# A change to a kernel

A Trainium2 kernel in Tile. Each change is traced through the code before it is run; then its result is given, and at the end why.

## The inputs

From the reference program:

~~~python
D_MODEL = 1024
BATCH = 1
SEQ = 2048
DEPTH = 2
DEC_BATCH = 1
DEC_SEQ = 64
PAST_LEN = 256
CHUNK = 64
HEAD_DIM = 64
N_HEADS_A = 16
N_KV_A = 2
WINDOW_A = 128
PAST_CHUNKS_A = WINDOW_A // CHUNK
N_HEADS_B = 16
PAST_CHUNKS_B = 8
REL_CLIP_B = 128
T5_BUCKETS = 32
T5_MAX_DIST = 128
WIDTH_A = N_HEADS_A * HEAD_DIM
WIDTH_B = N_HEADS_B * HEAD_DIM
IN_A = 2 * WIDTH_A + 2 * N_KV_A * HEAD_DIM
IN_B = 2 * WIDTH_B + 2 * N_HEADS_B * HEAD_DIM
EPS = 1e-6
NEG_INF = -1e30
kernel_name = 'hybrid_streaming_swa_sink_chunkband_step'
_drawn_inputs = setup_inputs
def setup_inputs(seed: int = 0) -> dict:
    key = jax.random.key(seed)
    ks = jax.random.split(key, 20)
    f32 = jnp.float32
    la = min(WINDOW_A, PAST_LEN)
    lb = min(PAST_CHUNKS_B * CHUNK, PAST_LEN)
    nrm = lambda k, shape, s=1.0: (jax.random.normal(k, shape, f32) * s).astype(f32)
    return {
        'x_prompt': nrm(ks[0], (BATCH, SEQ, D_MODEL)),
        'x_sample': nrm(ks[1], (DEC_BATCH, DEC_SEQ, D_MODEL)),
        'cache_k_a': nrm(ks[2], (DEC_BATCH, la, N_KV_A, HEAD_DIM)),
        'cache_v_a': nrm(ks[3], (DEC_BATCH, la, N_KV_A, HEAD_DIM)),
        'cache_k_b': nrm(ks[4], (DEC_BATCH, lb, N_HEADS_B, HEAD_DIM)),
        'cache_v_b': nrm(ks[5], (DEC_BATCH, lb, N_HEADS_B, HEAD_DIM)),
        't5_table': nrm(ks[6], (T5_BUCKETS, N_HEADS_A), 0.3),
        'norm_a': 1.0 + nrm(ks[7], (D_MODEL,), 0.02),
        'w_in_a': nrm(ks[8], (D_MODEL, IN_A), D_MODEL ** -0.5),
        'q_norm_a': 1.0 + nrm(ks[9], (HEAD_DIM,), 0.02),
        'k_norm_a': 1.0 + nrm(ks[10], (HEAD_DIM,), 0.02),
        'sinks_a': nrm(ks[11], (N_HEADS_A,), 0.5),
        'w_out_a': nrm(ks[12], (WIDTH_A, D_MODEL), WIDTH_A ** -0.5),
        'norm_b': 1.0 + nrm(ks[13], (D_MODEL,), 0.02),
        'w_in_b': nrm(ks[14], (D_MODEL, IN_B), D_MODEL ** -0.5),
        'q_norm_b': 1.0 + nrm(ks[15], (HEAD_DIM,), 0.02),
        'k_norm_b': 1.0 + nrm(ks[16], (HEAD_DIM,), 0.02),
        'rel_bias_b': nrm(ks[17], (N_HEADS_B, 2 * REL_CLIP_B + 1), 0.3),
        'w_out_b': nrm(ks[18], (WIDTH_B, D_MODEL), WIDTH_B ** -0.5),
    }
def setup_inputs(seed=0):
    import zlib
    import numpy as np
    out = dict(_drawn_inputs(seed))
    spreads = {}
    factors = {'t5_table': 2.804,
     'norm_a': 2.834,
     'q_norm_a': 8.0,
     'sinks_a': 64.0,
     'norm_b': 2.726,
     'q_norm_b': 8.0,
     'rel_bias_b': 4.377}
    for name, (base, spread) in spreads.items():
        noise = np.random.default_rng([zlib.crc32(name.encode()), seed]).standard_normal(out[name].shape)
        drawn = base * np.exp(spread * noise) if base else spread * noise
        out[name] = __import__('jax').numpy.asarray(drawn.astype(out[name].dtype))
    for name, factor in factors.items():
        out[name] = (out[name] * factor).astype(out[name].dtype)
    return out
~~~

## The kernel

This version passes the check below. Parts that the changes do not touch are left out, as marked.

~~~python
import math
from contextlib import ExitStack
import concourse.bass as bass
import concourse.tile as tile
from concourse import mybir
from concourse.masks import make_identity
from concourse._compat import with_exitstack
F32 = mybir.dt.float32
F32R = mybir.dt.float32r
AF = mybir.ActivationFunctionType
ALU = mybir.AluOpType
AX = mybir.AxisListType
P = 128
D = 1024
KC = 8
SEQ = 2048
TS = 64
TOK = SEQ + TS
UT = 256
NU = SEQ // UT
NT = SEQ // P
NO = 8
OT = TOK // NO
HD = 64
CA = 128
CB = 256
EPS = 1e-6
BIG = 1e30
VL = 383
WB = 3
XB = 3
XN = 7
EARLY = 3
MORE = 4.7
WN = 13
AVG_A = 5.02
AL, AP_ = 0.7, 4
BL, BP_ = 1.8, 4
FR = 0.6
KEEP = [1, 1] + [0] * (NU - 1)
PACE_B = 2.45
PACE_S = 2.9
QY = 1
QS = 0
NS = 4
@with_exitstack
def hybrid_encoder_kernel(
    ctx: ExitStack,
    tc: tile.TileContext,
    x0: bass.AP,
    x0_rows: bass.AP,
    w_kv_a: bass.AP,
    w_qg_a: bass.AP,
    w_o_a: bass.AP,
    w_in_b: bass.AP,
    w_o_b: bass.AP,
    norms: bass.AP,
    qk_gain: bass.AP,
    k_gain_row: bass.AP,
    sinks: bass.AP,
    t5_table: bass.AP,
    t5_onehot: bass.AP,
    rel_rev: bass.AP,
    ckt_a: bass.AP,
    cv_a: bass.AP,
    ckt_b: bass.AP,
    cv_b: bass.AP,
    ck_a_rows: bass.AP,
    ck_b_rows: bass.AP,
    y: bass.AP,
    ka_p: bass.AP,
    va_p: bass.AP,
    kb_p: bass.AP,
    vb_p: bass.AP,
    ka_s: bass.AP,
    va_s: bass.AP,
    kb_s: bass.AP,
    vb_s: bass.AP,
):
    nc = tc.nc
    cp = ctx.enter_context(tc.tile_pool(name="cp", bufs=1))
    sb = ctx.enter_context(tc.tile_pool(name="sb", bufs=2))
    pp = ctx.enter_context(tc.tile_pool(name="pp", bufs=2, space=bass.MemoryType.PSUM))
    dr = ctx.enter_context(tc.tile_pool(name="dr", bufs=1, space=bass.MemoryType.DRAM))
    uid = [0]
    def const(shape, name, dt=F32):
        return cp.tile(shape, dt, tag=name, name=name)
    def t(tag, shape, bufs=2, dt=F32):
        uid[0] += 1
        return sb.tile(shape, dt, tag=tag, name=f"{tag}_{uid[0]}", bufs=bufs)
    def psum(tag, cols, bufs, pool=None):
        uid[0] += 1
        return (pool or pp).tile([P, cols], F32, tag=tag, name=f"{tag}_{uid[0]}", bufs=bufs)
# ... lines 94 to 114 left out
    held = {}
    def constants():
        load(qkg, qk_gain)
        load(sink, sinks.partition_broadcast(P))
        load(tab[:32], t5_table)
        held["oh"] = oh = t("row", [P, VL], 2)
        load(oh[:32, :VL], t5_onehot)
        load(kgr, k_gain_row.partition_broadcast(P))
        nc.vector.tensor_scalar(qsc, qkg[:, 0:2], -1.0, 1.0, op0=ALU.mult, op1=ALU.mult)
        nc.vector.tensor_scalar(ksc, qkg[:, 2:4], HD ** 0.5, 1.0, op0=ALU.mult, op1=ALU.mult)
        nc.vector.tensor_scalar(nsink, sink, -1.0, 1.0, op0=ALU.mult, op1=ALU.mult)
        nc.vector.tensor_scalar(kgr, kgr, HD ** 0.5, 1.0, op0=ALU.mult, op1=ALU.mult)
    vec = dr.tile([2, 16, VL], F32, tag="vec", name="vec")
    skew = dr.tile([2, 16, P, VL], F32, tag="skew", name="skew")
    def behind(x, anchor):
        tc.add_manual_dep(
            x, anchor.name,
            mybir.DependencyInfo(mybir.DependencyClass.NoSync, mybir.DependencyReason.DATA),
            reason="order",
        )
    def bias_vectors_a():
        oh = held["oh"]
        ps = psum("tp", 512, 1)
        nc.tensor.matmul(ps[:16, :VL], tab[:32, :16], oh[:32, :VL], start=True, stop=True)
        held["va"] = va = t("row", [P, VL], 2)
        nc.vector.tensor_scalar(va[:16, :VL], ps[:16, :VL], -1.0, 1.0, op0=ALU.mult, op1=ALU.mult)
    def bias_vectors_b():
        held["vb"] = vb = t("res", [P, 2 * OT], 2)
        vr = t("res", [P, 2 * OT], 2)
        load(vr[:16, :257], rel_rev)
        nc.vector.memset(vb[:16, 0:127], 0.0)
        nc.vector.tensor_scalar(
            vb[:16, 127:383], vr[:16, 0:256], vr[:16, 0:1], -1.0, op0=ALU.subtract, op1=ALU.mult
        )
    def keep(layer):
        store(vec[layer], held[("va", "vb")[layer]][:16, :VL])
    def spread(layer, q):
        for h in range(4 * q, 4 * q + 4):
            row = t("row", [P, VL], 2)
            ld = load(row, vec[layer, h].partition_broadcast(P))
            st = store(skew[layer, h], row)
            if layer or q:
                behind(ld.ins, held["last"])
                behind(st.ins, held["last"])
    BT = const([P, 3 * 640], "BT")
# ... lines 160 to 189 left out
    def copy_caches(i):
        dst, src, n = (
            (ka_s, ck_a_rows[0], 64), (va_s, ck_a_rows[1], 64),
            (kb_s, ck_b_rows[0], 192), (vb_s, ck_b_rows[1], 192),
        )[i]
        behind(store(dst[0:n, :], src[64 : 64 + n, :]).ins, held["last"])
# ... lines 196 to 198 left out
    og = [dr.tile([P, KC, TOK], F32, tag=n, name=n) for n in ("oga", "ogb")]
    x1 = dr.tile([P, KC, TOK], F32, tag="x1", name="x1")
    xs = [dr.tile([P, 2 * KC * TOK], F32, tag=n, name=n) for n in ("xsa", "xsb")]
    class Item:
        pass
    class Background:
        def __init__(self):
            self.queue, self.anchors, self.cost, self.lazy = [], {}, 0.0, False
        def put(self, cost, fn, urgent=False, lazy=False):
            it = Item()
            it.fn, it.cost, it.urgent = fn, cost, urgent
            if urgent:
                self.queue.insert(sum(q.urgent for q in self.queue), it)
            else:
                self.queue.append(it)
            self.cost += cost
            if not (self.lazy or lazy):
                self.run(it)
            return it
        def anchor(self, *instructions):
            for r in instructions:
                self.anchors[r.ins.engine] = r.ins
        def run(self, it):
            if it.fn is None:
                return
            fn, it.fn = it.fn, None
            self.queue.remove(it)
            self.cost -= it.cost
            traced = nc.cur_bb.bb.instructions
            start = len(traced)
            fn()
            for x in traced[start:]:
                a = self.anchors.get(x.engine)
                if a is not None and self.lazy:
                    tc.add_manual_dep(
                        x, a.name,
                        mybir.DependencyInfo(mybir.DependencyClass.NoSync, mybir.DependencyReason.DATA),
                        reason="background",
                    )
        def drain(self, budget):
            while self.queue and budget > 0:
                budget -= self.queue[0].cost
                self.run(self.queue[0])
        def share(self, least, parts):
            self.drain(max(least, self.cost / parts))
    bg = Background()
    def load_weights(g, *specs):
        chunks, raws = [], []
        for src, C in specs:
            J = 512 // C
# ... lines 249 to 251 left out
        def fetch():
            c = len(raws)
            if c < len(chunks):
                src, C, J, _ = chunks[c]
                if spare and c % 2 and c > WB:
                    raw = t("p", [P, 640], 3)[:, :512]
                else:
                    raw = t("wraw", [P, 512], WB)
                rv = raw.rearrange("p (k c) -> p k c", k=J)
                held["w"] = load(rv, src).ins
                raws.append(rv)
        def split(i, w):
            def fn():
# ... lines 265 to 267 left out
                w.l = wl = t("wl", [P, J, C], WN, F32R)
                if g is None:
                    nc.scalar.copy(wh, rv)
                    nc.vector.tensor_tensor(wl, rv, wh.bitcast(F32), op=ALU.subtract)
# ... lines 272 to 282 left out
            return fn
        ws, todo = [], []
        for i, (_, C, J, k0) in enumerate(chunks):
            if k0 == 0:
                ws.append([])
            w = Item()
            todo.append((i, w))
            for j in range(J):
                ws[-1].append((w, j))
        def emit(m=len(chunks)):
            while len(raws) < min(WB + spare, len(chunks)):
                fetch()
            for _ in range(min(m, len(todo))):
                i, w = todo.pop(0)
                w.item = bg.put(0.66, split(i, w), lazy=filler.n > 0)
        return ws, fetch, emit
    def weights_of(w, k):
        wt, j = w[k]
        bg.run(wt.item)
        return wt.h[:, j, :], wt.l[:, j, :]
    def parts_of(xx, T, joint):
        if joint:
            return xx[:, : 4 * T].rearrange("p (k s) -> p k s", k=2), None
        v = xx[:, : 4 * T].rearrange("p (e k s) -> p e k s", e=2, k=2)
        return v[:, 0], v[:, 1]
    def load_act(src, o, T, squares=False, joint=False, lead=None, cache=None, cached=False):
# ... lines 309 to 311 left out
        def kept(c):
            return cache[:, o * 2 * KC + 4 * c * T : o * 2 * KC + 4 * (c + 1) * T]
# ... lines 314 to 319 left out
        def fetch():
            c = len(raws)
            if c < 4:
                raw = t("xraw", [P, 2 * OT], XB)
                rv = raw[:, : 2 * T].rearrange("p (k s) -> p k s", k=2)
                held["last"] = load(rv, src[:, 2 * c : 2 * c + 2, o : o + T]).ins
                raws.append(rv)
        def split(c):
            def fn():
                if len(raws) <= c:
                    bg.run(x.squares[c - XB])
                rv = raws[c]
                xx = t("xx", [P, 4 * OT], XN, F32R)
# ... lines 333 to 339 left out
                x.parts.append(parts)
                if cache is not None:
                    store(kept(c), xx[:, : 4 * T].bitcast(F32))
                if not squares:
                    fetch()
            return fn
        def square(c):
            def fn():
                s2 = t("res", [P, 2 * OT], 2)[:, : 2 * T].rearrange("p (k s) -> p k s", k=2)
                sq = nc.scalar.activation(s2, raws[c], AF.Square)
                if lead is not None and c > 0:
                    behind(sq.ins, held["wh"])
                part = t("sqr", [P, 2 * T if joint else T], 2)
# ... lines 353 to 355 left out
                else:
                    x.sum.append(part)
                if joint and c == 3:
                    nc.vector.tensor_copy(x.sum[0][:, T:], x.sum[0][:, :T])
                fetch()
            return fn
        for _ in range(XB):
            fetch()
            if lead is not None:
                lead()
        for c in range(4):
            x.items.append(bg.put(0.52, split(c), lazy=lead is not None and c == 3))
            if squares:
                x.squares.append(bg.put(0.7, square(c), lazy=lead is not None and c > 0))
        return x
    rr = [const([P, NT + 1], f"rms{l}") for l in range(2)]
    def token_scales(layer, unit, x, ps):
        for q, q2 in zip(x.items, x.squares):
            bg.run(q)
            bg.run(q2)
        part = x.sum[0]
        _, T, tiles = unit
        for i, (tt, t0, n) in enumerate(tiles):
            nc.tensor.matmul(ps[:, 2 * i : 2 * i + 2], part[:, i * P : (i + 1) * P], ones, start=True, stop=True)
        v = t("ms", [P, 4])
        w = len(tiles)
# ... lines 382 to 391 left out
    def row_scales(unit):
        _, T, tiles = unit
        w = len(tiles)
        tt = tiles[0][0]
        acc = t("ms", [P, 4])
        for i, (_, t0, n) in enumerate(tiles):
            r0 = (tt + i) * P
            for h in range(2):
# ... lines 400 to 458 left out
    def head_norm(n, src):
        H = src.shape[1] // HD
        f = []
        def squares():
            sq = t("sq", [P, 256], 2)
            f.append(t("f", [P, 4], 3))
            fv = f[0][:n, :H]
            for h in range(H):
                c = slice(h * HD, (h + 1) * HD)
                nc.vector.tensor_tensor_reduce(
                    out=sq[:n, c], in0=src[:, c], in1=src[:, c], op0=ALU.mult, op1=ALU.add,
                    scale=1.0, scalar=HD * EPS, accum_out=fv[:, h : h + 1],
                )
            nc.gpsimd.tensor_tensor(fv, fv, mhalf[:n, :H], op=ALU.pow)
        def scale():
            fv = f[0][:n, :H]
            sv = src.rearrange("p (h d) -> p h d", d=HD)
            nc.vector.tensor_tensor(sv, sv, fv.unsqueeze(2).to_broadcast([n, H, HD]), op=ALU.mult)
        return [bg.put(0.15 * H, squares, True), bg.put(0.1 * H, scale, True)]
    def gate(n, g):
        def fn():
            W = g.shape[1]
            e = t("sq", [P, 256], 2)
            nc.scalar.activation(e[:n, :W], g, AF.Tanh, scale=0.5)
            nc.vector.scalar_tensor_tensor(g, e[:n, :W], 1.0, g, op0=ALU.add, op1=ALU.mult)
        return [bg.put(0.3, fn)]
    def split_v(n, src, vt):
        sv = src.rearrange("p (h d) -> p h d", d=HD)
        nc.scalar.copy(vt[:n, :, 0:HD], sv)
        nc.gpsimd.tensor_tensor(vt[:n, :, HD:P], sv, vt[:n, :, 0:HD].bitcast(F32), op=ALU.subtract)
    def store_kv(layer, n, kn, v, kdst, vdst):
        def fn():
            ko = t("ko", [P, 2 * HD], 1)
            nc.gpsimd.tensor_tensor(ko[:n], kn, kgr[:n, layer, :], op=ALU.mult)
            store(kdst, ko[:n])
            store(vdst, v)
        return bg.put(0.1, fn)
    KA = const([P, SEQ], "KA", F32R)
    KB = const([P, SEQ], "KB", F32R)
    VT = const([P, NT, 2, P], "VT", F32R)
    KSA = const([P, CB + TS], "KSA", F32R)
    KSB = const([P, CB + TS], "KSB", F32R)
    VS = const([P, 3, 2, P], "VS", F32R)
    def split_to(dst_hi, dst_lo, src, scale=None):
        if scale is None:
            a = nc.scalar.copy(dst_hi, src)
            b = nc.vector.tensor_tensor(dst_lo, src, dst_hi.bitcast(F32), op=ALU.subtract)
        else:
            a = nc.scalar.activation(dst_hi, src, AF.Identity, scale=scale)
            b = nc.vector.scalar_tensor_tensor(
                dst_lo, src, scale, dst_hi.bitcast(F32), op0=ALU.mult, op1=ALU.subtract
            )
        return a, b
    def load_cache(ktsrc, vsrc, C, both):
        st = t("res", [P, 2 * OT], 2)
# ... lines 514 to 527 left out
    def transpose(out, in_):
        n = in_.shape[0]
        nc.tensor.transpose(out, in_, ident[:n, :n])
    halves = [slice(0, 64), slice(64, 128)]
    Q2 = [const([P, 512], f"q2_{i}", F32R) for i in range(2)]
    turn = [0]
    def zero(x):
        nc.gpsimd.memset(x.bitcast(F32), 0.0)
    for q in Q2:
        zero(q[64:128])
    def low_queries():
        turn[0] += 1
        return Q2[turn[0] % 2]
    class Filler:
        def __init__(self):
            self.jobs, self.n, self.gen, self.done, self.total = [], -1, None, 0.0, 0.0
            self.attending = False
        def add(self, prefetch, weights, gen, early=True):
            j = Item()
            j.prefetch, j.weights, j.gen, j.early = prefetch, weights, gen, early
            self.jobs.append(j)
        def step(self):
            if self.gen is None:
                self.n += 1
# ... lines 552 to 575 left out
            return True
        def to(self, mark):
            while self.done < mark - 0.01 and self.step():
                pass
    filler = Filler()
    finished = {}
    def layer_a():
        items = []
        st = Item()
        st.w, st.x, st.bias, st.emit = {}, {}, {}, {}
        def add_unit(qd, place, unit):
# ... lines 587 to 593 left out
            def prefetch():
                lead = None
                if qd == 0 and u == 0:
                    (st.wkv, st.w[0]), lead, st.emit[0] = load_weights(0, (w_kv_a, 256), (w_qg_a[0], 512))
                cache = None if qd < KEEP[u] else xs[0]
                sums = qd == 0 and u < 2
                if qd == 0 and u > 1:
                    row_scales(unit)
                st.x[qd, u] = x = load_act(x0, u * UT, T, sums, T == TS, lead, cache, qd > KEEP[u])
                if qd == 0 and u == 0:
                    constants()
                return x
            def weights(*m):
                if qd not in st.emit:
                    (st.w[qd],), _, st.emit[qd] = load_weights(0, (w_qg_a[qd], 512))
                st.emit[qd](*m)
                if qd == 0:
                    for q in st.x[0, 0].squares:
                        bg.run(q)
            def take_kv(it, ps):
                tt, t0, n = it.tile
                last = u == NU
                it.kv = pr = evacuate(0, tt, n, ps, 256, 0)
                kn, v = pr[:n, 0:128], pr[:n, 128:256]
                split_v(n, v, VS[:, 1] if last else VT[:, tt])
                it.knorm = head_norm(n, kn)
                if last:
                    it.knorm.append(store_kv(0, n, kn, v, ka_s[64:128, :], va_s[64:128, :]))
                elif tt == NT - 1:
                    it.knorm.append(store_kv(0, n, kn, v, ka_p, va_p))
            def take_qg(it, ps):
                tt, t0, n = it.tile
                it.pr, it.gate = evacuate(0, tt, n, ps, 512, 256)
                it.todo += head_norm(n, it.pr[:n, 0:256]) + gate(n, it.gate[:n])
                it.ready = True
            def both(gens):
                left, c = list(gens), [0.0] * len(gens)
                while left:
                    for g in list(left):
                        try:
                            yield next(g)
                        except StopIteration as e:
                            c[left.index(g)] = e.value
                            left.remove(g)
                return c
            def first():
                xc = st.x.pop((qd, u))
                pk = [psum("o", 512, 1), psum_a("sa", 512, 4)]
                kvs, qgs = [[], []], [[], []]
# ... lines 643 to 645 left out
                yield 2 * 3 * 256 / 2400
                for i, c in enumerate(both([project(it.tile, xc, st.w[qd], 512, o) for it, o in zip(mine, qgs)])):
                    if i == 7:
                        token_scales(0, unit, xc, psum("tp", 512, 1))
# ... lines 650 to 657 left out
            def gen():
                xc = st.x.pop((qd, u))
                heads_up = qd == 0 and unit is order[-1]
                if heads_up:
                    for it in mine:
# ... lines 663 to 666 left out
                for it in mine:
                    if qd == 0 and not heads_up:
                        out = []
                        c = yield from project(it.tile, xc, st.wkv, 256, out)
# ... lines 671 to 674 left out
                    take_qg(it, out[0])
                    if it is mine[-1]:
                        if qd == 0 and 1 <= place <= 3:
                            spread(0, place)
                        if qd == 2 and place == 0:
                            bias_vectors_b()
                            keep(1)
                        if qd == 2 and 1 <= place <= 4:
                            spread(1, place - 1)
                        if qd == 3 and 1 <= place <= 4:
                            copy_caches(place - 1)
                    yield c
            for it in mine:
                filler.total += 8 * (2 if it.tile[2] < P else 3) * (512 if qd else 768) / 2400
                it.mark = filler.total
            if qd == 0 and u == 0:
                mine[0].mark = filler.total
            if qd == 0 and unit is order[-1]:
                mine[0].mark += 8 * 3 * 256 / 2400
            filler.add(prefetch, weights if place == 0 else None, first if qd == 0 and u == 0 else gen, qd > 1)
        for qd in range(4):
            for place, unit in enumerate(order[2:5] + order[:2] + order[5:] if qd == 1 else order):
                add_unit(qd, place, unit)
        def keys(it):
            for q in it.knorm:
                bg.run(q)
            tt, t0, n = it.tile
            tp = psum_a("sa", 512, 4)[:, :n]
# ... lines 703 to 706 left out
            else:
                kd = [a[:, tt * P : (tt + 1) * P] for a in (KA, KB)]
            for kk, rows in zip(kd, halves):
                nc.scalar.activation(kk[0:64], tp[rows], AF.Identity, scale=gk[rows])
            for kk, rows in zip(kd, halves):
                nc.vector.scalar_tensor_tensor(
                    kk[64:128], tp[rows], gk[rows], kk[0:64].bitcast(F32),
                    op0=ALU.mult, op1=ALU.subtract,
                )
        def turned(it, done):
            tp = psum("tp", 512, 1)
            if it is not None:
                for q in it.todo:
                    bg.run(q)
                for j in range(2):
                    n = it.tile[2]
                    transpose(tp[:, j * n : (j + 1) * n], it.pr[:n, j * P : (j + 1) * P])
            if done is not None:
                for j in range(2):
                    m = done.tile[2]
                    transpose(tp[:, 256 + j * m : 256 + (j + 1) * m], done.G[:m, j * P : (j + 1) * P])
            if it is not None:
                queries(it, tp[:, : 2 * n])
            if done is not None:
                done.gt = gate_t(tp[:, 256 : 256 + 2 * m].rearrange("p (j s) -> p j s", j=2), m)
            if it is not None:
                lows(it)
        def queries(it, tp):
            n = it.tile[2]
            it.q1 = q1 = t("q1", [P, 4, P], 2, F32R)
            it.q2 = q2 = low_queries().rearrange("p (h s) -> p h s", h=4)
            d1 = [q1.rearrange("p (j e) s -> p j e s", e=2)[:, :, hh, :n] for hh in range(2)]
            d2 = [q2.rearrange("p (j e) s -> p j e s", e=2)[0:64, :, hh, :n] for hh in range(2)]
            src = [tp[r].rearrange("p (j s) -> p j s", j=2) for r in halves]
            for hh, rows in enumerate(halves):
                nc.scalar.activation(d1[hh][rows], src[hh], AF.Identity, scale=qsc[rows, 0:1])
            it.todo = []
            it.low = d1, d2, src
        def lows(it):
            d1, d2, src = it.low
            for hh, rows in enumerate(halves):
                nc.vector.scalar_tensor_tensor(
                    d2[hh], src[hh], qsc[rows, 0:1], d1[hh][rows].bitcast(F32),
                    op0=ALU.mult, op1=ALU.subtract,
                )
            for hh, rows in enumerate(halves):
                nc.vector.tensor_copy(d1[hh][halves[1 - hh]], d1[hh][rows].bitcast(F32))
        def scores(it):
            for q in it.todo:
                bg.run(q)
            qd = it.qd
            u = it.unit[0]
            tt, t0, n = it.tile
            if qd not in st.bias:
                st.bias[qd] = [bias_tile(0, 4 * qd + h) for h in range(4)]
            if it is items[0]:
                load_cache(ckt_a, cv_a, CA, False)
            bias = st.bias[qd]
            kv = qd // 2
            K = (KA, KB)[kv]
            if u == NU:
                K = (KSA, KSB)[kv]
                k0, nk, b0 = 0, CA + TS, 0
                it.vts = [(VS[:, 0, kv], P), (VS[:TS, 1, kv], TS)]
            elif tt == 0:
                k0, nk, b0 = 0, P, P
                it.vts = [(VT[:, 0, kv], P)]
            else:
                k0, nk, b0 = (tt - 1) * P, 2 * P, 0
                it.vts = [(VT[:, tt - 1, kv], P), (VT[:, tt, kv], P)]
            keys_ = K[:, k0 : k0 + nk]
            Sv = []
            for h in range(4):
                if h % 2 == 0:
                    S = psum_a("sa", 512, 4)
                    Sv += [S[:, 0:256], S[:, 256:512]]
                nc.tensor.matmul(Sv[h][:n, :nk], it.q1[:, h, :n], keys_, start=True, stop=False)
                nc.tensor.matmul(Sv[h][:n, :nk], it.q2[:, h, :n], keys_, start=False, stop=True)
            it.nm = nm = t("nm", [P, 4], 3)
            it.sm = sm = t("sm", [P, 4], 3)
            it.pe = []
            for j in range(2):
                p = t("p", [P, 640], 3)
                pv = p.rearrange("p (h k) -> p h k", h=2)
                it.pe.append(pv)
                nc.gpsimd.tensor_copy(pv[:n, :, nk], nsink[:n, 4 * qd + 2 * j : 4 * qd + 2 * j + 2])
                for h in (2 * j, 2 * j + 1):
                    mi = nc.vector.tensor_tensor_reduce(
                        out=pv[:n, h % 2, :nk], in0=Sv[h][:n, :nk], in1=bias[h][:n, b0 : b0 + nk],
                        op0=ALU.add, op1=ALU.min, scale=1.0,
                        scalar=nsink[:n, 4 * qd + h : 4 * qd + h + 1], accum_out=nm[:n, h : h + 1],
                    )
                for h in (2 * j, 2 * j + 1):
                    ex = nc.scalar.activation(
                        pv[:n, h % 2, : nk + 1], pv[:n, h % 2, : nk + 1], AF.Exp,
                        scale=-1.0, bias=nm[:n, h : h + 1], accum_out=sm[:n, h : h + 1],
                    )
            bg.anchor(mi, ex)
            nc.vector.reciprocal(sm[:n], sm[:n])
            it.G = G = t("G", [P, 256])
            nc.gpsimd.tensor_tensor(
                G[:n].rearrange("p (h d) -> p h d", d=HD),
                it.gate[:n].rearrange("p (h d) -> p h d", d=HD),
                sm[:n].unsqueeze(2).to_broadcast([n, 4, HD]),
                op=ALU.mult,
            )
        def values(it):
            qd = it.qd
            tt, t0, n = it.tile
            ph = t("ph", [P, 6, 256], 2, F32R)
            pl = t("pl", [P, 6, 256], 2, F32R)
            hi, lo = [], []
            for c, (vt, kn) in enumerate(it.vts):
                PT = psum_a("sa", 512, 4)
                for h in range(4):
                    transpose(PT[:kn, h * n : (h + 1) * n], it.pe[h // 2][:n, h % 2, c * P : c * P + kn])
                hi.append(ph[:kn, 2 * c : 2 * c + 2, :].rearrange("p a b -> p (a b)")[:, : 4 * n])
                lo.append(pl[:kn, 2 * c : 2 * c + 2, :].rearrange("p a b -> p (a b)")[:, : 4 * n])
                bg.anchor(*split_to(hi[c], lo[c], PT[:kn, : 4 * n]))
            it.hi, it.lo = hi, lo
        def outputs(it):
            qd = it.qd
            tt, t0, n = it.tile
            hi, lo = it.hi, it.lo
            O = psum("o", 512, 1)
            m = len(it.vts)
            for c, (vt, kn) in enumerate(it.vts):
                nc.tensor.matmul(O[:, : 4 * n], vt, hi[c], start=c == 0, stop=False)
                nc.tensor.matmul(O[:, : 4 * n], vt, lo[c], start=False, stop=c == m - 1)
            finish_pairs(
                O[:, : 4 * n].rearrange("p (j e s) -> p j e s", j=2, e=2),
                it.gt,
                n,
                og[0][:, 2 * qd : 2 * qd + 2, tt * P : tt * P + n],
            )
            key = 0, it.unit[0]
            finished[key] = finished.get(key, 0) + 1
        def pipeline():
            N = len(items)
            for i in range(-3, N + 1):
                c0 = filler.done
                end = c0 + 5.2
                if i + 3 < N:
                    end = max(items[i + 3].mark, c0 + AVG_A)
                filler.attending = i >= 0
                if 0 <= i < N:
                    scores(items[i])
                    bg.share(AL, AP_)
                filler.to(c0 + 0.3 * (end - c0))
                if 0 <= i - 1:
                    values(items[i - 1])
                    bg.share(AL, AP_)
                if 0 <= i + 2 < N and items[i + 2].qd == 0:
                    filler.to(c0 + 0.6 * (end - c0))
                    keys(items[i + 2])
                filler.to(c0 + 0.8 * (end - c0))
                turned(items[i + 2] if 0 <= i + 2 < N else None, items[i - 1] if 0 <= i - 1 else None)
                filler.to(c0 + 0.95 * (end - c0))
                if 0 <= i - 1:
                    outputs(items[i - 1])
                filler.to(end)
                assert i + 3 >= N or items[i + 3].ready
        return pipeline
    def gate_t(GT, n):
        J = GT.shape[1]
        gt = t("gt", [P, 256], 1)
        gtv = gt[:, : J * n].rearrange("p (j s) -> p j s", j=J)
        nc.scalar.activation(gtv, GT, AF.Identity, scale=0.5)
        return gtv
    def finish_pairs(Ov, gtv, n, dst):
        J = gtv.shape[1]
        o1 = t("o1", [P, 256])
        o1v = o1[:, : J * n].rearrange("p (j s) -> p j s", j=J)
        for hh, rows in enumerate(halves):
            nc.scalar.copy(o1v[rows], Ov[64:128, :, hh, :])
        for hh, rows in enumerate(halves):
            nc.vector.tensor_tensor(o1v[rows], Ov[0:64, :, hh, :], o1v[rows], op=ALU.add)
        nc.gpsimd.tensor_tensor(o1v, gtv, o1v, op=ALU.mult)
        store(dst, o1v)
    def layer_b():
        its = []
        st = Item()
        st.w, st.x, st.bias, st.emit = {}, {}, {}, {}
        def add_unit(hp, unit):
# ... lines 891 to 896 left out
            def prefetch():
                for j in range(NO):
                    assert finished["x1", j] == 2 or j * OT >= u * UT + T
                st.x[hp, u] = x = load_act(x1, u * UT, T, hp == 0, T == TS, None, xs[1], hp > 0)
                return x
            def weights(*m):
                if hp not in st.emit:
                    (st.w[hp],), _, st.emit[hp] = load_weights(1, (w_in_b[hp], 512))
                st.emit[hp](*m)
            def gen():
                xc = st.x.pop((hp, u))
                it.prs, it.todo = [], []
                it.gate = t("pb", [P, 2, P], 5)
                for e, (tt, t0, n) in enumerate(tiles):
                    out = []
                    c = yield from project((tt, t0, n), xc, st.w[hp], 512, out)
                    if hp == 0 and e == 0:
                        token_scales(1, unit, xc, psum("pj", 512, 2))
                    pr = evacuate(1, tt, n, out[0], 512, P, it.gate[:, e])
                    it.prs.append(pr)
                    v, kn = pr[:n, 256:384], pr[:n, 128:256]
                    split_v(n, v, VS[:, 2] if last else VT[:, tt])
                    it.todo += head_norm(n, pr[:n, 0:256]) + gate(n, it.gate[:n, e])
                    if last:
                        it.todo.append(store_kv(1, n, kn, v, kb_s[192:256, cols], vb_s[192:256, cols]))
                    elif tt >= NT - 4:
                        o = (tt - (NT - 4)) * P
                        it.todo.append(store_kv(1, n, kn, v, kb_p[o : o + P, cols], vb_p[o : o + P, cols]))
                    it.ready = e == len(tiles) - 1
                    yield c
            filler.total += 8 * (6 if T == UT else 2) * 512 / 2400
            it.mark = filler.total
            filler.add(prefetch, weights if u == 0 else None, gen)
        for hp in range(8):
            for unit in order:
                add_unit(hp, unit)
        def queries(it):
            for q in it.todo:
                bg.run(q)
            u, T, tiles = it.unit
            gk = ksc[:, 1:2]
            if u == 1:
                load_cache(ckt_b[it.hp], cv_b[it.hp], CB, True)
            tp = psum("tp", 512, 1)
            for pr, (tt, t0, n) in zip(it.prs, tiles):
                for j in range(2):
                    transpose(tp[:, j * T + t0 : j * T + t0 + n], pr[:n, j * P : (j + 1) * P])
            it.q1 = q1 = t("q1", [P, 2, UT], 2, F32R)
            it.q2 = q2 = low_queries().rearrange("p (h s) -> p h s", h=2)
            if u == NU:
                kd = [a[:, CB : CB + TS] for a in (KSA, KSB)]
            else:
                kd = [a[:, u * UT : (u + 1) * UT] for a in (KA, KB)]
            qt = [tp[r, 0:T] for r in halves]
            kt = [tp[r, T : 2 * T] for r in halves]
            for hh, rows in enumerate(halves):
                nc.scalar.activation(q1[rows, hh, :T], qt[hh], AF.Identity, scale=qsc[rows, 1:2])
                nc.scalar.activation(kd[hh][rows], kt[hh], AF.Identity, scale=gk[rows])
            def low(hh, rows):
                def fn():
                    nc.vector.scalar_tensor_tensor(
                        q2[rows, hh, :T], qt[hh], qsc[rows, 1:2], q1[rows, hh, :T].bitcast(F32),
                        op0=ALU.mult, op1=ALU.subtract,
                    )
                    nc.vector.scalar_tensor_tensor(
                        kd[hh][halves[1 - hh]], kt[hh], gk[rows], kd[hh][rows].bitcast(F32),
                        op0=ALU.mult, op1=ALU.subtract,
                    )
                    nc.vector.tensor_copy(q1[halves[1 - hh], hh, :T], q1[rows, hh, :T].bitcast(F32))
                return fn
            it.todo = [bg.put(1.0, low(hh, rows), True) for hh, rows in enumerate(halves)]
        def scores(it, i, h):
            u, T, tiles = it.unit
            hp = it.hp
            if hp not in st.bias:
                st.bias[hp] = [bias_tile(1, 2 * hp + e) for e in range(2)]
            bias = st.bias[hp][h]
            last = u == NU
            tt, t0, n = tiles[i]
            if i == 0 and h == 0:
                for q in it.todo:
                    bg.run(q)
                it.sm = t("sm", [P, 4], 3)
                it.nm = t("nm", [P, 4], 3)
                it.p, it.ph, it.pl = {}, {}, {}
                it.base = 0 if last else max(tt - 4, 0)
            if last:
                K, k0, nk = (KSA, KSB)[h], 0, CB + TS
                near, b0 = P, 256
            else:
                kt0 = max(tt - 4, 0)
                K, k0, nk = (KA, KB)[h], kt0 * P, (tt - kt0 + 1) * P
                near, b0 = max(nk - 256, 0), 640 - nk
            S = psum_b("sb", 1024, 2)
            rows = halves[h]
            o = 512 - near
            for c0, c1 in ((0, near), (near, nk)):
                if c0 == c1:
                    continue
                kk = K[:, k0 + c0 : k0 + c1]
                dst = S[:n, o + c0 : o + c1]
                nc.tensor.matmul(dst, it.q1[:, h, t0 : t0 + n], kk, start=True, stop=False)
                nc.tensor.matmul(dst, it.q2[:, h, t0 : t0 + n], kk, start=False, stop=True)
            nmh = it.nm[:n, 2 * i + h : 2 * i + h + 1]
            it.p[i, h] = p = t("p", [P, 640], 3)
            mi = nc.vector.tensor_tensor_reduce(
                out=p[:n, :nk], in0=S[:n, o : o + nk], in1=bias[:n, b0 : b0 + nk],
                op0=ALU.add, op1=ALU.min, scale=1.0, scalar=3e38, accum_out=nmh,
            )
            ex = nc.scalar.activation(
                p[:n, :nk], p[:n, :nk], AF.Exp,
                scale=-1.0, bias=nmh, accum_out=it.sm[:n, 2 * i + h : 2 * i + h + 1],
            )
            bg.anchor(mi, ex)
            if i == len(tiles) - 1 and h == 1:
                w = 2 * len(tiles)
                nc.vector.reciprocal(it.sm[:n, :w], it.sm[:n, :w])
                it.G = G = t("G", [P, 256])
                for e in range(len(tiles)):
                    nc.gpsimd.tensor_tensor(
                        G[:n, e * P : (e + 1) * P].rearrange("p (h d) -> p h d", d=HD),
                        it.gate[:n, e].rearrange("p (h d) -> p h d", d=HD),
                        it.sm[:n, 2 * e : 2 * e + 2].unsqueeze(2).to_broadcast([n, 2, HD]),
                        op=ALU.mult,
                    )
        def values(it, i, h, lows=()):
            lows = list(lows)
            u, T, tiles = it.unit
            last = u == NU
            tt, t0, n = tiles[i]
            if i == 0:
                it.ph[h] = t("ph", [P, 6, 256], 2, F32R)
                it.pl[h] = t("pl", [P, 6, 256], 2, F32R)
            if last:
                sizes, kb = [P, P, TS], 0
            else:
                kt0 = max(tt - 4, 0)
                sizes, kb = [P] * (tt - kt0 + 1), kt0 - it.base
            PT = psum_b("sb", 1024, 2)
            PTv = PT.rearrange("p (c x) -> p c x", x=P)
            for c, kn in enumerate(sizes):
                transpose(PTv[:kn, c, :n], it.p[i, h][:n, c * P : c * P + kn])
                if lows:
                    lows.pop(0)()
            full = sum(kn == P for kn in sizes)
            groups = [(0, full, P)]
            if last:
                groups.append((2, 1, TS))
            for c, m, kn in groups:
                bg.anchor(*split_to(
                    it.ph[h][:kn, kb + c : kb + c + m, t0 : t0 + n],
                    it.pl[h][:kn, kb + c : kb + c + m, t0 : t0 + n],
                    PTv[:kn, c : c + m, :n],
                ))
            it.sizes = sizes
            for low in lows:
                low()
        def outputs(it, h):
            u, T, tiles = it.unit
            last = u == NU
            n = tiles[0][2]
            sizes = it.sizes
            if h == 0:
                it.O = psum("o", 512, 1)
            else:
                GT = psum("tp", 512, 1)
                for e, (_, t0, _) in enumerate(tiles):
                    transpose(GT[:, t0 : t0 + n], it.G[:n, e * P : (e + 1) * P])
                gt = gate_t(GT[:, :T].rearrange("p (j s) -> p j s", j=1), T)
            mm = []
            if last:
                for c, kn in enumerate(sizes):
                    mm.append((VS[:kn, c, h], c, kn, 0, TS))
            else:
                ta, tb = tiles[0][0], tiles[1][0]
                for kt in range(max(tb - 4, 0), ta + 1):
                    mm.append((VT[:, kt, h], kt - it.base, P, 0, UT))
                if ta >= 4:
                    mm.append((VT[:, ta - 4, h], ta - 4 - it.base, P, 0, P))
                mm.append((VT[:, tb, h], tb - it.base, P, P, UT))
            def high(x):
                vt, c, kn, q0, q1_ = mm[x]
                nc.tensor.matmul(
                    it.O[:, h * T + q0 : h * T + q1_], vt, it.ph[h][:kn, c, q0:q1_],
                    start=x == 0, stop=x == len(mm) - 1,
                )
            def low(x):
                vt, c, kn, q0, q1_ = mm[x]
                M = HD if kn == P else P
                nc.tensor.matmul(
                    it.O[:M, h * T + q0 : h * T + q1_], vt[:, :M], it.pl[h][:kn, c, q0:q1_],
                    start=False, stop=False,
                )
            high(0)
            yield [lambda x=x: low(x) for x in range(len(mm))]
            for x in range(1, len(mm)):
                high(x)
            if h == 1:
                finish_pairs(
                    it.O[:, : 2 * T].rearrange("p (j e s) -> p j e s", j=1, e=2),
                    gt,
                    T,
                    og[1][:, it.hp : it.hp + 1, u * UT : u * UT + T],
                )
                finished[1, u] = finished.get((1, u), 0) + 1
        def pipeline():
            filler.attending = False
            bg.lazy = True
            for q in Q2:
                zero(q[0:64, 256:512])
            filler.to(its[1].mark - 5.12)
            queries(its[0])
            filler.to(its[1].mark)
            filler.attending = True
            prev = pend = None
            for x, it in enumerate(its):
                heads = [(i, h) for h in range(2) for i in range(len(it.unit[2]))]
                c0 = filler.done
                end, near = c0 + (PACE_B if len(heads) == 4 else PACE_S) * len(heads), 1e9
                if x + 2 < len(its):
                    near = its[x + 2].mark
                    if len(its[x + 1].unit[2]) + len(its[x + 2].unit[2]) < 4:
                        near += MORE
                    end = max(its[x + 2].mark, min(end, its[x + 3].mark - 1.0 if x + 3 < len(its) else end))
                def goal(s):
                    filler.to(c0 + min((end - c0) * s / (2 * len(heads)), (near - c0) * s / NS))
                for y, (i, h) in enumerate(heads):
                    scores(it, i, h)
                    bg.share(BL, BP_)
                    goal(2 * y + 1)
                    nxt = None
                    if pend is not None:
                        out = outputs(*pend)
                        lows = next(out)
                    else:
                        out, lows = (), ()
                    if prev is not None:
                        values(*prev, lows)
                        for _ in out:
                            pass
                        bg.share(BL, BP_)
                        if prev[1] == len(prev[0].unit[2]) - 1:
                            nxt = prev[0], prev[2]
                    prev = it, i, h
                    pend = nxt
                    goal(2 * y + 2)
                    if y == (QY if len(heads) == 4 else QS) and x + 1 < len(its):
                        queries(its[x + 1])
                        near = 1e9
                assert x + 2 >= len(its) or its[x + 2].ready
            def whole(it, h):
                out = outputs(it, h)
                for low in next(out):
                    low()
                for _ in out:
                    pass
            values(*prev)
            filler.to(filler.done + 2.6)
            if pend is not None:
                whole(*pend)
            filler.to(filler.done + 2.6)
            whole(prev[0], prev[2])
        return pipeline
    def output_jobs(layer, half, xin, xout):
        st = Item()
        st.x, st.emit = {}, None
        def weights(*m):
            if st.emit is None:
                (st.w,), _, st.emit = load_weights(None, ((w_o_a, w_o_b)[layer][half], 512))
            st.emit(*m)
        def add_unit(j):
            o = j * OT
            def prefetch():
                for u, T, tiles in units:
                    if u * UT < o + OT and u * UT + T > o:
                        assert finished[layer, u] == (4 * len(tiles), 8)[layer]
                st.x[j] = x = load_act(og[layer], o, OT)
                return x
            def gen():
                oc = st.x.pop(j)
                w = st.w
                for m in range(4):
                    if m % 2 == 0:
                        c = 4 * half + m
                        res = t("res", [P, 2 * OT], 2)
                        rv = res.rearrange("p (k s) -> p k s", k=2)
                        load(rv, xin[:, c : c + 2, o : o + OT])
                    ps = psum("pj", 512, 2)
                    for k in range(KC):
                        oh, ol = (a[:, k % 2, :] for a in oc.parts[k // 2])
                        wh, wl = (a[:, m * P : (m + 1) * P] for a in weights_of(w, k))
                        nc.tensor.matmul(ps[:, :OT], wh, oh, start=k == 0, stop=False)
                        nc.tensor.matmul(ps[:, :OT], wh, ol, start=False, stop=False)
                        nc.tensor.matmul(ps[:, :OT], wl, oh, start=False, stop=k == KC - 1)
                        if k < KC - 1:
                            yield 3 * OT / 2400
                    nc.vector.tensor_tensor(rv[:, m % 2], ps[:, :OT], rv[:, m % 2], op=ALU.add)
                    if m % 2:
                        store(xout[:, c : c + 2, o : o + OT], rv)
                    if m == 3:
                        key = ("x1", "y")[layer], j
                        finished[key] = finished.get(key, 0) + 1
                    yield 3 * OT / 2400
            filler.total += 96 * OT / 2400
            filler.add(prefetch, weights if j == 0 else None, gen)
        for j in range(NO):
            add_unit(j)
    with tc.manual_schedule(engines={mybir.EngineType.PE}):
# ... lines 1205 to 1210 left out
        with tc.tile_pool(name="pa", bufs=4, space=bass.MemoryType.PSUM) as scores_pool[0]:
            attend_a()
        with tc.tile_pool(name="pb", bufs=2, space=bass.MemoryType.PSUM) as scores_pool[0]:
            attend_b()
        filler.attending = False
        filler.to(filler.total)
_OUTS = [
    (P, KC, TOK),
# ... lines 1219 to 1227 left out
def _t5_onehot():
    import numpy as np
    rel = np.arange(VL) - 255
    n = np.abs(rel)
    lim = [12, 16, 23, 32, 46, 64, 91]
    large = 8 + np.sum(n[:, None] >= np.array(lim)[None, :], axis=1)
    b = np.where(rel > 0, 16, 0) + np.where(n < 8, n, large)
    oh = np.zeros((32, VL), np.float32)
    oh[b, np.arange(VL)] = 1.0
    return oh
def kernel(**inputs):
# ... lines 1239 to 1244 left out
    def kblocks(w):
        n = w.shape[1]
        return w.reshape(4, 2, P, n).transpose(0, 2, 1, 3)
# ... lines 1248 to 1302 left out
    for name, arr in ins.items():
        arr = np.ascontiguousarray(arr)
        arrays[f"in_{name}_dram"] = arr
        args.append(
            nc.dram_tensor(f"in_{name}_dram", arr.shape, _mybir.dt.from_np(arr.dtype), kind="ExternalInput").ap()
        )
    for i, shape in enumerate(_OUTS):
        args.append(nc.dram_tensor(f"out_{i}_dram", shape, _mybir.dt.float32, kind="ExternalOutput").ap())
    with _tile.TileContext(nc, schedule_with_timeline_sim=True) as tc:
        hybrid_encoder_kernel(tc, *args)
    r = _run(nc, [arrays], core_ids=[0])
# ... lines 1314 to 1319 left out
~~~

## The check

Each version is built for the chip and then run in the instruction-level simulator with its race detector on. The run must end, and the outputs must be finite and agree with the reference within bounds. A version can fail by a data race, a semaphore race, a deadlock, NaN or inf, wrong values, a read of memory that it has not written, or a refusal by the build. The simulator fills memory that was never written with NaN and refuses most reads of bytes that still belong to an earlier tile. Tile gives a tile its slot at its first write; tiles of one tag take their slots in the order in which the code first writes them, while other ready work may be reordered; a deadlock over slots is found when the kernel is built.

## Change 1, to the kernel above

~~~diff
--- before.py
+++ after.py
@@ -37,6 +37,7 @@
 AL, AP_ = 0.7, 4
 BL, BP_ = 1.8, 4
 FR = 0.6
+VM = HD + 8
 KEEP = [1, 1] + [0] * (NU - 1)
 PACE_B = 2.45
 PACE_S = 2.9
@@ -1082,7 +1083,7 @@
                 )
             def low(x):
                 vt, c, kn, q0, q1_ = mm[x]
-                M = HD if kn == P else P
+                M = VM if kn == P else P
                 nc.tensor.matmul(
                     it.O[:M, h * T + q0 : h * T + q1_], vt[:, :M], it.pl[h][:kn, c, q0:q1_],
                     start=False, stop=False,
@@ -1108,7 +1109,13 @@
             queries(its[0])
             filler.to(its[1].mark)
             filler.attending = True
-            prev = pend = None
+            def whole(it, h):
+                out = outputs(it, h)
+                for low in next(out):
+                    low()
+                for _ in out:
+                    pass
+            prev, pend, step = None, [], 0
             for x, it in enumerate(its):
                 heads = [(i, h) for h in range(2) for i in range(len(it.unit[2]))]
                 c0 = filler.done
@@ -1124,37 +1131,31 @@
                     scores(it, i, h)
                     bg.share(BL, BP_)
                     goal(2 * y + 1)
-                    nxt = None
-                    if pend is not None:
-                        out = outputs(*pend)
-                        lows = next(out)
-                    else:
-                        out, lows = (), ()
                     if prev is not None:
+                        step += 1
+                        if prev[1] == 0:
+                            while len(pend) > 1:
+                                whole(*pend.pop(0)[:2])
+                        out = lows = ()
+                        if pend and pend[0][2] < step - 1:
+                            out = outputs(*pend.pop(0)[:2])
+                            lows = next(out)
                         values(*prev, lows)
                         for _ in out:
                             pass
                         bg.share(BL, BP_)
                         if prev[1] == len(prev[0].unit[2]) - 1:
-                            nxt = prev[0], prev[2]
+                            pend.append((prev[0], prev[2], step))
                     prev = it, i, h
-                    pend = nxt
                     goal(2 * y + 2)
                     if y == (QY if len(heads) == 4 else QS) and x + 1 < len(its):
                         queries(its[x + 1])
                         near = 1e9
                 assert x + 2 >= len(its) or its[x + 2].ready
-            def whole(it, h):
-                out = outputs(it, h)
-                for low in next(out):
-                    low()
-                for _ in out:
-                    pass
             values(*prev)
-            filler.to(filler.done + 2.6)
-            if pend is not None:
-                whole(*pend)
-            filler.to(filler.done + 2.6)
+            while pend:
+                whole(*pend.pop(0)[:2])
+            filler.to(filler.done + 5.2)
             whole(prev[0], prev[2])
         return pipeline
     def output_jobs(layer, half, xin, xout):
~~~

### Trace

1. The diff, hunk by hunk.
 - `VM = HD + 8`: a new constant, 72.
 - `M = VM if kn == P else P` in layer B's `outputs.low`: the stationary slice `vt[:, :M]` and the PSUM output `it.O[:M, ...]` (tag `o`, 1 slot) grow from 64 to 72 partitions.
 - `whole` moves above the unit loop, and `pend` becomes a list of (item, head, step).
 - The loop body: `outputs` for a finished head starts one step later. It touches `o`, `tp` (1 slot), `ph`/`pl` (2 slots), `G` (2 slots), and `VT`/`VS` reads.
 - The tail: a `while pend` loop, and one `filler.to(filler.done + 5.2)` replaces two of 2.6.

2. Is M = 72 legal and correct? `VT` and `VS` are `[P, .., 2, P]`. Columns 0:64 of a `vt` hold the high V and 64:128 the low V (`split_v` writes both). The wider product adds low V times low P for 8 columns into `O[64:72]`. `finish_pairs` adds `Ov[64:128]` to `Ov[0:64]`, so the extra term is a real second-order term of the same product and reduces the error.
 The Trainium skill's PSUM page says that on trn2 a matmul write sets bits for whole 32-partition quadrants, here partitions 0 to 95. `high(0)` has `start=True`, M = 128, and `mm[0]` covers 0..UT, so those bits are already set with real data. All lows follow `high(0)`. This closes.

3. Does head 1's `start=True` harm head 0's group in the same bank? `pend` is first in, first out, and each entry is either run by `whole` or exhausted by `for _ in out` before the next. Head 0's group is complete when head 1's begins. Closed.

4. Step numbers for a two-tile unit A, then B. `values` runs one loop trip behind `scores`.
 - step 2: v(A,1,0), append (A,0,2).
 - step 3: v(A,0,1); 2 < 2 is false, no output.
 - step 4: 2 < 3, outputs(A,0) with v(A,1,1); append (A,1,4).
 - step 5 (B, y=1): v(B,0,0); 4 < 4 is false.
 - step 6 (B, y=2): 4 < 5, outputs(A,1) with v(B,1,0).
 Before the change outputs(A,1) ran at step 5, that is at B's y=1.

5. Slots of `ph`/`pl`. At step 5 the slots hold A's head 1 and B's head 0; A's head 0 was read out at step 4. A one-tile unit N after A: step 5 appends (N,0,5); step 6 finds two entries and runs `whole(A,1)` before allocating; step 7 runs `whole(N,0)`; step 8 outputs (N,1). Never more than two are live. `G` of A is read at B's y=2, and B's own `G` is first written at y=3. These close.

6. Is a source overwritten in trace order before the late outputs? `VT` tiles are rewritten by the next `hp`, many units later than the lookahead of about three. `VS` slots 0 and 1 are rewritten by `load_cache` when `queries` runs for `u == 1`, so the position of the short unit in `order` matters: outputs(N,1) comes at the following unit's y=2, after that unit's `queries` call at y=1. The line defining `order` is left out. Layer A's `mine[0].mark += 8 * 3 * 256 / 2400` for `order[-1]` fits a two-tile last unit, which would put one more unit between. Not settled, and the verdict does not rest on it.

7. Slots of `tp`. `queries` writes `tp = psum("tp", 512, 1)`, and its closures `low(hh, rows)` read `qt` and `kt`, which are slices of that `tp`. They are deferred: `it.todo = [bg.put(1.0, low(hh, rows), True) ...]` with `bg.lazy = True`. `outputs` for head 1 takes `GT = psum("tp", 512, 1)`, the same single slot.
 Old order in a two-tile unit: y=1 outputs (with GT), then `goal(4)`, then `queries`; the lows finish by the next unit's scores at the latest, and the next GT is after that. New order: `queries` at the end of y=1, then GT at y=2 in the same unit. Do both lows get traced between?

8. Between them stand `scores(it, 0, 1)` (it runs only its own `it.todo`, and only for i=0, h=0), one `bg.share(BL, BP_)`, and `goal(5)`. The share's budget is max(1.8, cost/4). The lows cost 1.0 each: alone, 1.8 → 0.8 → -0.2, both run. With urgent items ahead of them, not: urgent items are inserted after the earlier urgent ones.

9. Which urgent items are ahead? `head_norm` puts two, 0.15·4 = 0.6 and 0.1·4 = 0.4, when a tile's projection ends, before `yield c`. In a run of two-tile units: `filler.to(its[1].mark)` gives c0 = mark[1] at x=0. A unit's work is 8·6·512/2400 = 10.24, so `end` = max(c0 + 10.24, about c0 + 9.8) = mark[x+2], and the next c0 is mark[x+2] again.
 `goal(4)` is c0 + min(10.24/2, 10.24) = c0 + 5.12. That is exactly one tile of work: the first tile of its[x+2]. `goal(3)` is c0 + 3.84. The tile's final `yield c` falls in `goal(4)`, after the last share of y=1 and right before `queries`. So 0.6 and 0.4 sit ahead of the lows. (`project` and `step` are partly left out; the marks and the `yield c` line fix this total.)

10. The share at y=2: 1.8 - 0.6 = 1.2, - 0.4 = 0.8, - 1.0 (low 0) = -0.2. Low 1 remains. It would run only with budget above 2.0, a queue costing more than 8. The known items are 1.0 + 0.3 (gate) + 2.0 = 3.3. Prefetched activation and weight splits could raise this for some units of `hp` 0 or a change of `hp`, but eight shares of at least 1.8 per unit drain the queue, so not in every unit. `goal(5)` runs filler, whose `weights_of` runs only weight items.

11. Follow low 1. `outputs(A,1)` now traces the GT transposes; their first write needs the `tp` slot, held until low 1 has read it. Then `values` traces its PT transposes and `bg.anchor(*split_to(...))`. Only afterwards does the second `bg.share` trace low 1, and `run` adds a dependency of each of its Vector instructions on the anchor, the Vector half of `split_to`. That half reads PT, written by PE after GT. PE stands under `manual_schedule`, so GT comes first on PE.
 Cycle: GT waits for low 1; low 1 waits for `split_to`; `split_to` waits for PT; PT stands behind GT.

12. Could the short unit already do this in the passing code? There `queries` falls at y=0 and GT at y=1; its goals use other paces, so a tile end need not fall just before `queries`. In the new code that unit's GT moves to the next unit's y=0, after `scores` forces the lows. So the exposure moves from one short unit to the ordinary units, where the timing meets it.

13. The tail: `while pend` runs the remaining entries in order, then `whole(prev[0], prev[2])`. Its last head's `ph` is allocated with at most two live. Closed.

14. Weighing: M = 72, `o`, `ph`/`pl` and `G` hold. The `VS` question is open and would give wrong values later. The `tp` cycle is met first, when the kernel is built, in ordinary two-tile units from x=1 on wherever the queue is short. What could save the change is a fuller background queue or hidden filler steps that shift the tile end. The forecast is a deadlock over the `tp` slot.

Verdict before the run: it deadlocks (chance of passing: 21 in 100).

### Result

The version deadlocked.

~~~text
DeadlockException: Deadlock detected!
Tile wraw_2619_12831 (needed by I-12832, InstDMACopy from kernel.py::262) is waiting for a slot of tag 'wraw' of pool 'sb' (bufs=3); all of that tag's slots are held by wraw_2592_12724, wraw_2593_12726, wraw_2594_12728.
Tile tp_2462_12116 (needed by I-12117, InstMatmult from kernel.py::531) is waiting for a slot of tag 'tp' of pool 'pp' (bufs=1); all of that tag's slots are held by tp_2455_12080.
Tile xraw_2491_12247 (needed by I-12248, InstDMACopy from kernel.py::326) is waiting for a slot of tag 'xraw' of pool 'sb' (bufs=3); all of that tag's slots are held by xraw_2481_12209, xraw_2482_12211, xraw_2483_12213.
If the tiles on a line above must be live at the same time, raise bufs= for their tag or give some of them another tag.
  line 1312, in kernel: with _tile.TileContext(nc, schedule_with_timeline_sim=True) as tc:
~~~

## Trying a fix

Steps 7 to 11 found it: tp_2462, refused at the transpose of line 531, is `GT`; its holder tp_2455 is the `tp` of `queries`, which the second `low` still reads. The 'wraw' and 'xraw' lines likely follow. Both lows must be traced before any `GT`.

~~~diff
--- before.py
+++ after.py
@@ -966,5 +966,5 @@
                     nc.vector.tensor_copy(q1[halves[1 - hh], hh, :T], q1[rows, hh, :T].bitcast(F32))
                 return fn
-            it.todo = [bg.put(1.0, low(hh, rows), True) for hh, rows in enumerate(halves)]
+            it.todo = st.lows = [bg.put(1.0, low(hh, rows), True) for hh, rows in enumerate(halves)]
         def scores(it, i, h):
             u, T, tiles = it.unit
@@ -1061,4 +1061,6 @@
                 it.O = psum("o", 512, 1)
             else:
+                for q in st.lows:
+                    bg.run(q)
                 GT = psum("tp", 512, 1)
                 for e, (_, t0, _) in enumerate(tiles):
~~~

The last readers of the `queries` tile are now traced before `GT`, and their anchors are then the instructions of an earlier `scores`, whose PE work precedes `GT`; the cycle is gone, also for calls through `whole`. A low that already ran is skipped. The remaining risk is step 6: `VS` may be rewritten before the short unit's late outputs. The printed conditions put unit 0 first and a two-tile unit last, which makes that unlikely. Chance of passing: 84 in 100.

The patched version passed the check.

The pass bears out the cause; the patch was not run on a chip. It cures the fault: the closures run before `GT`, and the later outputs stay. It gives up deferring those closures past that point. That exactly the second `low` remained rests on steps 9 and 10, with `step` partly and the body of `project` wholly left out. Tracing both closures before `GT` is enough, but the "must" above is stricter than the rule: they only may not be ordered after PE work that stands behind `GT`.

## Why change 1 failed

The deciding rule is that a one-slot tag is free only when the last reader of its tile is done, so that reader may not wait for work queued behind the next write. The slot count stands in `psum("tp", 512, 1)`, and the PE order comes from `manual_schedule`. Before the change, `GT` preceded `queries(its[x + 1])` in two-tile units.

On a chip. The build stops while the instructions are being ordered, so no program exists and nothing reaches a chip.

The trace in hindsight. The forecast was right. Steps 7 and 11 decided it: the reused `tp` slot and the closed cycle. The result settles the doubt of step 14, that a fuller queue might save the change. It does not show which unit stopped, nor that exactly one closure was left; the budget count of steps 9 and 10 rests on `project`, of which only calls are printed (step 9 calls it partly left out), on `step`, partly left out, and on an assumed run of two-tile units. Step 6 left `VS` open over the hidden `order`; the patched version keeps that later order of the outputs and passed, so no fault showed there. The widened product of step 2 and the `ph` and `G` slots of step 5 also stand in the patched version. Step 1 has one slip: the slice `vt[:, :M]` grows from 64 to 72 columns, and only the output grows in partitions.

To carry over. When a change moves the first write of a tile past another user of its tag, and the tag's slots may all be held, list the deferred readers of the earlier tiles and check that none of them waits, through its data, its queue or an added ordering edge, for work queued behind the new write. Tracing them before that write, with earlier anchors, is one way to ensure it.
